# A change to a kernel

A Trainium2 kernel in Tile for eight cores. Each change is traced through the code before it is run; then its result is given, and at the end why.

## The inputs

From the reference program:

~~~python
D_MODEL = 1024
BATCH = 1
SEQ = 1024
DEPTH = 1
ATT_GROUPS = ((128, 1), (512, 4), (2048, 16))
ATT_HEADS_PER_GROUP = 4
ATT_HEADS = ATT_HEADS_PER_GROUP * len(ATT_GROUPS)
ATT_HEAD_DIM = 128
ATT_BLOCK = 128
ATT_W = ATT_HEADS * ATT_HEAD_DIM
ATT_OUT_W = ATT_HEADS_PER_GROUP * ATT_HEAD_DIM
RET_HEADS = 4
RET_QK_DIM = D_MODEL // RET_HEADS
RET_V_DIM = 2 * D_MODEL // RET_HEADS
RET_QK_W = RET_HEADS * RET_QK_DIM
RET_V_W = RET_HEADS * RET_V_DIM
RET_CHUNK = 128
D_FF = 4 * D_MODEL
IN_SPLITS = (ATT_W, ATT_W, ATT_W, RET_QK_W, RET_QK_W, RET_V_W, RET_V_W, D_MODEL, D_MODEL)
IN_W = sum(IN_SPLITS)
EPS = 1e-6
kernel_name = 'hybrid_dilated_attention_retention_block'
_drawn_inputs = setup_float32
def setup_float32(seed: int = 0) -> dict:
    key = jax.random.key(0)
    ks = jax.random.split(key, 14)
    def nrm(k, shape, scale):
        return scale * jax.random.normal(k, shape, jnp.float32)
    return {
        'x': nrm(ks[0], (BATCH, SEQ, D_MODEL), 1.0),
        'norm1_g': 1.0 + nrm(ks[1], (DEPTH, D_MODEL), 0.02),
        'w_in': nrm(ks[2], (DEPTH, D_MODEL, IN_W), D_MODEL ** -0.5),
        'q_norm_g': 1.0 + nrm(ks[3], (DEPTH, ATT_HEADS, ATT_HEAD_DIM), 0.02),
        'k_norm_g': 1.0 + nrm(ks[4], (DEPTH, ATT_HEADS, ATT_HEAD_DIM), 0.02),
        'ret_gn_g': 1.0 + nrm(ks[5], (DEPTH, RET_V_W), 0.02),
        'ret_gn_b': nrm(ks[6], (DEPTH, RET_V_W), 0.02),
        'w_proj_a': nrm(ks[7], (DEPTH, ATT_OUT_W, D_MODEL), ATT_OUT_W ** -0.5),
        'w_proj_b': nrm(ks[8], (DEPTH, RET_V_W, D_MODEL), RET_V_W ** -0.5),
        'w_out': nrm(ks[9], (DEPTH, D_MODEL, D_MODEL), D_MODEL ** -0.5),
        'norm2_g': 1.0 + nrm(ks[10], (DEPTH, D_MODEL), 0.02),
        'w_up': nrm(ks[11], (DEPTH, D_MODEL, D_FF), D_MODEL ** -0.5),
        'w_down': nrm(ks[12], (DEPTH, D_FF, D_MODEL), D_FF ** -0.5),
    }
def setup_float32(seed=0):
    import zlib
    import numpy as np
    out = dict(_drawn_inputs(seed))
    spreads = {}
    factors = {'norm1_g': 3.518,
     'q_norm_g': 8.0,
     'k_norm_g': 8.0,
     'ret_gn_g': 8.0,
     'ret_gn_b': 8.0,
     'norm2_g': 11.417}
    for name, (base, spread) in spreads.items():
        noise = np.random.default_rng([zlib.crc32(name.encode()), seed]).standard_normal(out[name].shape)
        drawn = base * np.exp(spread * noise) if base else spread * noise
        out[name] = jnp.asarray(drawn.astype(out[name].dtype))
    for name, factor in factors.items():
        out[name] = (out[name] * factor).astype(out[name].dtype)
    return out
def setup_inputs():
    return {k: jnp.asarray(v).astype(jnp.bfloat16) for k, v in setup_float32(0).items()}
~~~

## The kernel

This version passes the check below. Parts that the changes do not touch are left out, as marked.

~~~python
import numpy as np
import ml_dtypes
import concourse.bass as bass
from concourse import mybir
BF = mybir.dt.bfloat16
F32 = mybir.dt.float32
ALU = mybir.AluOpType
ACT = mybir.ActivationFunctionType
EPS = 1e-6
P = 128
NEG = -1.0e30
MANUAL = {mybir.EngineType.PE}
LNEXP = "natural_log_exp_and_others"
GROUPS = [list(range(8))]
def input_shard_spec():
    return {}
def _att_bias():
    i = np.arange(128)[:, None].astype(np.float64)
    j = np.arange(128)[None, :].astype(np.float64)
    out = np.zeros((4, 128, 3, 256), np.float32)
    for p in range(4):
        for g, dil in enumerate((1, 4, 16)):
# ... lines 23 to 33 left out
def _ret_table():
    b = np.arange(128)[:, None].astype(np.float64)
    c = np.arange(1024)[None, :].astype(np.float64)
    out = np.zeros((4, 128, 1024), np.float64)
    for p in range(4):
        lg = np.log(1.0 - 2.0 ** (-5.0 - p))
        d = c - b
        out[p] = np.where(d >= 0, np.exp(lg * np.maximum(d, 0.0)), 0.0) / 16.0
    return out.astype(ml_dtypes.bfloat16)
def _consts():
    eye = np.eye(128, dtype=np.float32)
    E = np.zeros((128, 4, 224), np.float32)
    for r in range(4):
        for i in range(r, 128, 4):
            E[i, r, 96 + (i - r) // 4] = 1.0
    H = np.zeros((128, 516), np.float32)
    for l in range(128):
        H[l, 4 * l + 3] = 1.0
    return np.concatenate([eye, E.reshape(128, 896), H], axis=1).astype(ml_dtypes.bfloat16)
def kernel(tc, ins, outs):
# ... lines 54 to 60 left out
    wup_d = ins["w_up"][0].rearrange("(k p) c -> p k c", p=P)
    wdn_d = ins["w_down"][0].rearrange("(k p) c -> p k c", p=P)
# ... lines 63 to 68 left out
    vec, act, pe, pool, sp = nc.vector, nc.scalar, nc.tensor, nc.gpsimd, nc.sync
    def bank(ps, tag, dtype=F32, name=None):
        n = 512 if dtype == F32 else 1024
        return ps.tile([P, n], dtype, tag=tag, name=name or tag)
    with tc.sbuf_pool(name="base", bufs=1, side="left") as base, \
            tc.sbuf_pool(name="wlate", bufs=1, side="left") as wl:
        ident = base.tile([P, 128], BF, name="ident")
        ones = base.tile([P, 128], BF, name="ones")
        sr = base.tile([P, 16, 512], BF, name="sr")
        send = sr[:, 0:8, :]
        recv = sr[:, 8:16, :]
        gat = sr[:].rearrange("p (r a) f -> p r (a f)", a=2)
        x_own = base.tile([P, 1024], BF, name="x_own")
        xT_own = base.tile([P, 8, 128], BF, name="xT_own")
        xg_own = base.tile([P, 8, 128], BF, name="xg_own")
        rB_own = base.tile([P, 128], F32, name="rB_own")
        prow = base.tile([8, 128], BF, name="prow")
        pcol = base.tile([P, 8], F32, name="pcol")
        gBT = base.tile([P, 8, 128], BF, name="gBT")
        g2T = base.tile([P, 8, 128], BF, name="g2T")
# ... lines 89 to 93 left out
        def load_x1():
            for t in range(4, 8):
                sp.dma_start(out=xt[t], in_=x[t * P:(t + 1) * P, :])
# ... lines 97 to 99 left out
        wout = wl.tile([P, 8, 1024], BF, name="wout")
        XT = wl.tile([P, 16, 512], BF, name="XT")
        W3 = wl.tile([P, 24, 512], BF, name="W3")
        wup0 = wl.tile([P, 8, 512], BF, name="wup0")
        wup = [wup0[:], W3[:, 0:8, :], W3[:, 8:16, :], W3[:, 16:24, :], XT[:, 0:8, :], XT[:, 8:16, :]]
        xT = XT[:].rearrange("p (k a) b -> p k (a b)", a=2)
        def w3(a, b, k):
            return W3[:, a:b, :].rearrange("p a b -> p (a b)").rearrange("p (k c) -> p k c", k=k)
        def load_up(i):
            sp.dma_start(out=wup[i], in_=wup_d[:, :, i * 512:(i + 1) * 512])
        right = tc.sbuf_pool(name="wproj", bufs=1, side="right")
        wp = right.__enter__()
        wpa = wp.tile([P, 4, 1024], BF, name="wpa")
        wpb = wp.tile([P, 16, 1024], BF, name="wpb")
        wgb = wp.tile([P, 8, 1024], BF, name="wgb")
        def prefetch():
            sp.dma_start(out=wgb[:], in_=w_in[:, :, 11776:12800])
            sp.dma_start(out=wpa[:], in_=wproja)
            sp.dma_start(out=wpb[:, 0:8, :], in_=wprojb[:, 0:8, :])
            sp.dma_start(out=wpb[:, 8:16, :], in_=wprojb[:, 8:16, :])
            sp.dma_start(out=wout[:], in_=wout_d)
            load_up(0)
        lnexp_after, pre_silu = [], []
        def nosync(later, earlier):
            tc.add_manual_dep(later.ins, earlier.ins.name,
                              mybir.DependencyInfo(mybir.DependencyClass.NoSync, mybir.DependencyReason.DATA), reason="table order")
        def rsqrt(dst, src, bias=0.0):
            a = act.activation(out=dst, in_=src, func=ACT.Ln, bias=bias)
            e = act.activation(out=dst, in_=dst, func=ACT.Exp, scale=-0.5)
            pre_silu.append(e)
            for p_ in lnexp_after:
                nosync(a, p_)
        def x_prep(ps, tag, ss, t, junk):
            tp = bank(ps, tag, BF)
            for k in range(8):
                pe.transpose(tp[:, k * 128:(k + 1) * 128], xt[t][:, k * 128:(k + 1) * 128], ident[:])
            vec.tensor_tensor(out=xT[:, :, t * 128:(t + 1) * 128],
                              in0=tp[:].rearrange("p (k t) -> p k t", k=8), in1=gBT[:], op=ALU.mult)
        def x_sq(ss, t, junk):
            act.activation(out=junk, in_=xt[t], func=ACT.Square, accum_out=ss[:, t:t + 1])
        def drive(units, *steps):
            for u in units:
                u()
                for g in steps:
                    next(g, None)
        def drain(g):
            for _ in g:
                pass
        def warm(ps, tag):
            tp = bank(ps, tag)
            for k in range(32):
                pe.matmul(tp[:, 0:128], lhsT=ones[:], rhs=ones[:], start=True, stop=True)
        def g_prep(ps, tag):
            tp = bank(ps, tag, BF)
            pe.transpose(tp[:, 0:8], prow[0:8, :], ident[0:8, 0:8])
            vec.tensor_copy(out=pcol[:, 0:8], in_=tp[:, 0:8])
            vec.tensor_copy(out=gBT[:], in_=pcol[:, 0:8].unsqueeze(2).to_broadcast([P, 8, 128]))
        def own_prep(ar, ps, tag):
            tp0 = bank(ps, tag, BF)
            pe.transpose(tp0[:, 0:8], prow2[0:8, :], ident[0:8, 0:8])
            g2c = ar.tile([P, 8], F32, name="g2c")
            vec.tensor_copy(out=g2c[:], in_=tp0[:, 0:8])
            pool.tensor_copy(out=g2T[:], in_=g2c[:].unsqueeze(2).to_broadcast([P, 8, 128]))
            tp = bank(ps, tag, BF)
            for k in range(8):
                pe.transpose(tp[:, k * 128:(k + 1) * 128], x_own[:, k * 128:(k + 1) * 128], ident[:])
            vec.tensor_copy(out=xT_own[:].rearrange("p k t -> p (k t)"), in_=tp[:])
            pool.tensor_tensor(out=xg_own[:], in0=xT_own[:], in1=gBT[:], op=ALU.mult)
            so = ar.tile([P, 1], F32, name="so")
            act.activation(out=x_own[:], in_=x_own[:], func=ACT.Square, accum_out=so[:])
            mo = ar.tile([P, 1], F32, name="mo")
            vec.tensor_scalar(out=mo[:], in0=so[:], scalar1=1.0 / 1024, scalar2=EPS, op0=ALU.mult, op1=ALU.add)
            ro = ar.tile([P, 1], F32, name="ro")
            rsqrt(ro[:], mo[:])
            rb = ar.tile([P, 128], BF, name="rbo", bufs=1)
            vec.tensor_scalar(out=rb[:], in0=ones[:], scalar1=ro[:], scalar2=None, op0=ALU.mult)
            yield
            rp = bank(ps, tag)
            pe.matmul(rp[:, 0:128], lhsT=rb[:], rhs=ident[:], start=True, stop=True)
            vec.tensor_copy(out=rB_own[:], in_=rp[:, 0:128])
        prow2 = base.tile([8, 128], BF, name="prow2")
        qrow = base.tile([6, 128], BF, name="qrow")
        def common_loads():
            pool.dma_start(out=prow2[:], in_=ins["norm2_g"][0].rearrange("(k p) -> k p", p=P))
            sp.dma_start(out=x_own[:], in_=x[bass.ds(spid * P, P), :])
        def retention():
            with tc.sbuf_pool(name="ret", bufs=1, side="left") as ar, \
                    tc.sbuf_pool(name="rwork", bufs=2, side="left") as wk_, \
                    tc.psum_pool(name="rps", bufs=1) as ps:
                ss = ar.tile([P, 8], F32, name="ss")
                wq, wk, wv, wg = w3(0, 4, 8), w3(4, 8, 8), W3[:, 8:16, :], W3[:, 16:24, :]
                rt = ar.tile([P, 1024], BF, name="rt")
                gnG = ar.tile([P, 512], BF, name="gnG")
                gnB = ar.tile([P, 512], BF, name="gnB")
                sp.dma_start(out=wq, in_=w_in[:, :, bass.ds(pair * 256 + 4608, 256)])
                sp.dma_start(out=wk, in_=w_in[:, :, bass.ds(pair * 256 + 5632, 256)])
                sp.dma_start(out=wv, in_=w_in[:, :, bass.ds(pair * 512 + 6656, 512)])
# ... lines 197 to 203 left out
                qT = ar.tile([P, 2, 1024], BF, name="qT")
                kT = ar.tile([P, 2, 1024], BF, name="kT")
                v = ar.tile([P, 8, 512], BF, name="v")
                sgt = ar.tile([P, 8, 512], BF, name="sgt")
                G2 = ar.tile([P, 8, 512], BF, name="G2")
                mse = ar.tile([P, 8], F32, name="mse")
                r2 = ar.tile([P, 8], F32, name="r2")
                r1 = ar.tile([P, 8], F32, name="r1")
                epsr = ar.tile([P, 8], F32, name="epsr")
                sT = [ar.tile([P, (8 - j) * 128], BF, name=f"sT{j}") for j in range(8)]
                class PS:
                    def tile(self, shape, dtype, tag=None, name=None):
                        return ps.tile(shape, dtype, tag=tag, name=name, bufs={"tp": 2, "mm": 3, "o": 3}[tag])
# ... lines 217 to 221 left out
                def stats(h):
                    s = slice(4 * h, 4 * h + 4)
                    vec.tensor_scalar(out=mse[:, s], in0=ss[:, s], scalar1=1.0 / 1024, scalar2=EPS, op0=ALU.mult, op1=ALU.add)
                    vec.reciprocal(out=r2[:, s], in_=mse[:, s])
                    rsqrt(r1[:, s], mse[:, s])
                    vec.tensor_scalar(out=epsr[:, s], in0=mse[:, s], scalar1=EPS, scalar2=None, op0=ALU.mult)
                def proj_T(dst, w, h, d):
                    pt = bank(psx, "mm")
                    for k in range(8):
                        pe.matmul(pt[:], lhsT=w[:, k, d * 128:(d + 1) * 128], rhs=xT[:, k, h * 512:(h + 1) * 512],
                                  start=(k == 0), stop=(k == 7))
                    act.copy(out=dst[:, d, h * 512:(h + 1) * 512], in_=pt[:])
                def proj_v(t):
                    pt = bank(psx, "mm")
                    for k in range(8):
                        pe.matmul(pt[:], lhsT=xT[:, k, t * 128:(t + 1) * 128], rhs=wv[:, k, :],
                                  start=(k == 0), stop=(k == 7))
                    act.activation(out=v[:, t, :], in_=pt[:], func=ACT.Copy, scale=r2[:, t:t + 1])
                silus = []
                def proj_g(t):
                    pt = bank(psx, "mm")
                    for k in range(8):
                        pe.matmul(pt[:], lhsT=xT[:, k, t * 128:(t + 1) * 128], rhs=wg[:, k, :],
                                  start=(k == 0), stop=(k == 7))
                    sl = act.activation(out=sgt[:, t, :], in_=pt[:], func=ACT.Silu, scale=r1[:, t:t + 1])
                    silus.append(sl)
                    for p_ in pre_silu:
                        nosync(sl, p_)
                    pool.tensor_tensor(out=G2[:, t, :], in0=sgt[:, t, :], in1=gnB[:], op=ALU.mult)
                    pool.tensor_tensor(out=sgt[:, t, :], in0=sgt[:, t, :], in1=gnG[:], op=ALU.mult)
                def qk(h, j):
                    q0 = max(j, 4 * h) * 128
                    n = (h + 1) * 512 - q0
                    pt = bank(psx, "mm")
                    for d in range(2):
                        pe.matmul(pt[:, 0:n], lhsT=kT[:, d, j * 128:(j + 1) * 128], rhs=qT[:, d, q0:q0 + n],
                                  start=(d == 0), stop=(d == 1))
                    o = q0 - j * 128
                    vec.tensor_tensor(out=sT[j][:, o:o + n], in0=pt[:, 0:n], in1=rt[:, o:o + n], op=ALU.mult)
                def av(i):
                    o = bank(psx, "o")
                    for j in range(i + 1):
                        pe.matmul(o[:], lhsT=sT[j][:, (i - j) * 128:(i - j + 1) * 128], rhs=v[:, j, :],
                                  start=(j == 0), stop=(j == i))
                    st = wk_.tile([P, 6], F32, tag="st", name="st")
                    mv = wk_.tile([P, 2], F32, tag="mv", name="mv")
                    rs = wk_.tile([P, 1], F32, tag="rs", name="rs")
                    nm = wk_.tile([P, 1], F32, tag="nm", name="nm")
                    vec.bn_stats(out=st[:], in_=o[:])
                    vec.bn_aggr(out=mv[:], in_=st[:])
                    rsqrt(rs[:], mv[:, 1:2], epsr[:, i:i + 1])
                    vec.tensor_scalar(out=nm[:], in0=mv[:, 0:1], scalar1=rs[:], scalar2=-1.0, op0=ALU.mult, op1=ALU.mult)
                    nr = wk_.tile([P, 512], BF, tag="nr", name="nr")
                    act.activation(out=nr[:], in_=o[:], func=ACT.Identity, bias=nm[:], scale=rs[:])
                    t1 = wk_.tile([P, 512], BF, tag="t1", name="t1")
                    vec.tensor_tensor(out=t1[:], in0=nr[:], in1=sgt[:, i, :], op=ALU.mult)
                    t2 = wk_.tile([P, 512], BF, tag="t2", name="t2")
                    vec.tensor_tensor(out=t2[:], in0=t1[:], in1=G2[:, i, :], op=ALU.add)
                    def fin():
                        tp = bank(psx, "tp", BF)
                        for c in range(4):
                            pe.transpose(tp[:, c * 128:(c + 1) * 128], t2[:, c * 128:(c + 1) * 128], ident[:])
                        act.copy(out=send[:, i, :], in_=tp[:, 0:512])
                    return fin
                def avs(chunks):
                    f = None
                    for i in chunks:
                        n = av(i)
                        yield
                        if f:
                            f()
                        f = n
                    yield
                    f()
                def junk():
                    return wk_.tile([P, 1024], BF, tag="junk", name="junk")[:]
                def xp(t, sq=True):
                    x_prep(psx, "tp", ss, t, None)
                    if sq:
                        x_sq(ss, t, junk())
                for t in range(4):
                    xp(t)
                drive([lambda d=d: proj_T(qT, wq, 0, d) for d in range(2)])
                stats(0)
                drive([lambda d=d: proj_T(kT, wk, 0, d) for d in range(2)])
                drive([lambda t=t: (proj_v(t), xp(t + 4)) for t in range(4)])
                own = own_prep(wk_, psx, "tp")
                drive([lambda d=d: proj_T(qT, wq, 1, d) for d in range(2)], own)
                stats(1)
                for t in range(8):
                    proj_g(t)
                    if t < 4:
                        qk(0, t)
                load_up(3)
                pre = act.preload_act_table_set(LNEXP)
                for si in silus:
                    nosync(pre, si)
                lnexp_after.append(pre)
                g = avs(range(4))
                drive([lambda d=d: proj_T(kT, wk, 1, d) for d in range(2)], g)
                load_up(1)
                def v_qk(t):
                    proj_v(t)
                    qk(1, 2 * t - 8)
                    qk(1, 2 * t - 7)
                drive([lambda t=t: v_qk(t) for t in range(4, 8)], g)
                drain(g)
                load_up(2)
                drain(avs(range(4, 8)))
                lnexp_after.clear()
                sched.__exit__(None, None, None)
        def attention():
            with tc.sbuf_pool(name="att", bufs=1, side="left") as ar, \
                    tc.sbuf_pool(name="awork", bufs=2, side="left") as wk_, \
                    tc.psum_pool(name="aps", bufs=1) as ps:
                ss = ar.tile([P, 8], F32, name="ss")
                wqk = [w3(2 * n, 2 * n + 2, 8) for n in range(6)]
                wv = w3(12, 18, 8).rearrange("p k (g c) -> p k g c", g=3)
                wga = w3(18, 22, 8)
                bias = ar.tile([P, 3, 256], F32, name="bias")
                cm = ar.tile([P, 1412], BF, name="cm")
                for m, nm in ((0, "q_norm_g"), (1, "k_norm_g")):
                    sp.dma_start(out=qrow[3 * m:3 * m + 3, :],
                                 in_=ins[nm][0].rearrange("(g h) d -> g h d", h=4)[:, bass.ds(pair, 1), :].rearrange("g h d -> (g h) d"))
                for g in range(3):
                    for m in range(2):
# ... lines 348 to 356 left out
                E = cm[:, 0:896].rearrange("p (r c) -> p r c", r=4)
                H = cm[:, 896:1412]
                qT = [ar.tile([P, 1024], BF, name=f"qT{g}") for g in range(3)]
                kT = [ar.tile([P, 1024], BF, name=f"kT{g}") for g in range(3)]
                va = ar.tile([P, 8, 128], BF, name="va")
                vb = ar.tile([P, 8, 256], BF, name="vb")
                mse = ar.tile([P, 8], F32, name="mse")
                r1 = ar.tile([P, 8], F32, name="r1")
                epsr = ar.tile([P, 8], F32, name="epsr")
                hilo = ar.tile([P, 8, 2], BF, name="hilo")
                rS = ar.tile([P, 8], F32, name="rS")
                eB = ar.tile([P, 1024], BF, name="eB")
                rB = ar.tile([P, 1024], F32, name="rB")
                gqk = ar.tile([P, 6], F32, name="gqk")
                class PS:
                    def tile(self, shape, dtype, tag=None, name=None):
                        return ps.tile(shape, dtype, tag=tag, name=name, bufs={"g": 3, "mm": 3, "o": 1, "den": 1}[tag])
                psx = PS()
                sched = tc.manual_schedule(engines=MANUAL)
                sched.__enter__()
                warm(psx, "g")
                g_prep(psx, "g")
                def stats(h):
                    s = slice(4 * h, 4 * h + 4)
                    vec.tensor_scalar(out=mse[:, s], in0=ss[:, s], scalar1=1.0 / 1024, scalar2=EPS, op0=ALU.mult, op1=ALU.add)
                    rsqrt(r1[:, s], mse[:, s])
                    vec.tensor_scalar(out=epsr[:, s], in0=mse[:, s], scalar1=EPS, scalar2=None, op0=ALU.mult)
                    vec.tensor_copy(out=hilo[:, s, 0], in_=r1[:, s])
                    vec.tensor_tensor(out=hilo[:, s, 1], in0=r1[:, s], in1=hilo[:, s, 0], op=ALU.subtract)
                    for src, dst in ((epsr, eB), (r1, rB)):
                        dg = wk_.tile([P, 4, 128], BF, tag="pB", name="dg")
                        vec.tensor_tensor(out=dg[:], in0=ident[:].unsqueeze(1).to_broadcast([P, 4, 128]),
                                          in1=src[:, s].unsqueeze(2).to_broadcast([P, 4, 128]), op=ALU.mult)
                        pb = bank(psx, "g")
                        pe.matmul(pb[:], lhsT=ones[:], rhs=dg[:].rearrange("p a b -> p (a b)"), start=True, stop=True)
                        act.copy(out=dst[:, h * 512:(h + 1) * 512], in_=pb[:])
                def stats_s(h):
                    s = slice(4 * h, 4 * h + 4)
                    pr = bank(psx, "g")
                    for r in range(4):
                        for j in range(4):
                            pe.matmul(pr[:, 2 * r:2 * r + 2], lhsT=E[:, r, 96 - 32 * j:224 - 32 * j], rhs=hilo[:, 4 * h + j, :],
                                      start=(j == 0), stop=(j == 3))
                    vec.tensor_reduce(out=rS[:, s], in_=pr[:, 0:8].rearrange("p (r t) -> p r t", t=2),
                                      axis=mybir.AxisListType.X, op=ALU.add)
                fins = []
                def proj_qk(h, g, m):
# ... lines 404 to 409 left out
                    sq = wk_.tile([P, 512], BF, tag="sq", name="sq")
                    act.activation(out=sq[:], in_=pt[:], func=ACT.Square)
                    def fin():
                        vec.tensor_tensor(out=sq[:], in0=sq[:], in1=eB[:, hs], op=ALU.add)
                        sp_ = bank(psx, "g")
                        pe.matmul(sp_[:], lhsT=ones[:], rhs=sq[:], start=True, stop=True)
                        rr = wk_.tile([P, 512], F32, tag="f", name="rr", bufs=3)
                        act.activation(out=rr[:], in_=sp_[:], func=ACT.Ln, scale=1.0 / 128)
                        act.activation(out=rr[:], in_=rr[:], func=ACT.Exp, scale=-0.5)
                        vec.scalar_tensor_tensor(out=dst[:, hs], in0=pt[:], scalar=gqk[:, 3 * m + g:3 * m + g + 1], in1=rr[:],
                                                 op0=ALU.mult, op1=ALU.mult)
                    fins.append(fin)
                    if len(fins) > 1:
                        fins.pop(0)()
                def tok_s(ap, h, r):
                    return ap[:, h * 512:(h + 1) * 512].rearrange("p (l r) -> p l r", r=4)[:, :, r]
                def proj_va(t):
                    pt = bank(psx, "mm")
                    for k in range(8):
                        pe.matmul(pt[:, 0:128], lhsT=xT[:, k, t * 128:(t + 1) * 128], rhs=wv[:, k, 0, :],
                                  start=(k == 0), stop=(k == 7))
                    act.activation(out=va[:, t, :], in_=pt[:, 0:128], func=ACT.Copy, scale=r1[:, t:t + 1])
                def proj_vb(t):
                    pt = bank(psx, "mm")
                    for k in range(8):
                        pe.matmul(pt[:, 0:256], lhsT=tok_s(xT[:, k, :], t // 4, t % 4), rhs=wv[:, k, 1:3, :].rearrange("p a b -> p (a b)"),
                                  start=(k == 0), stop=(k == 7))
                    act.activation(out=vb[:, t, :], in_=pt[:, 0:256], func=ACT.Copy, scale=rS[:, t:t + 1])
                def soft(h):
                    mA = wk_.tile([P, 4], BF, tag="mA", name="mA")
                    mB = wk_.tile([P, 4], BF, tag="mB", name="mB")
                    sA, sB = [], []
                    for u in range(4):
                        c = 4 * h + u
                        nA = 128 if c == 0 else 256
                        k0 = 0 if c == 0 else (c - 1) * 128
                        pt = bank(psx, "g")
                        pe.matmul(pt[:, 0:nA], lhsT=qT[0][:, c * 128:(c + 1) * 128], rhs=kT[0][:, k0:k0 + nA], start=True, stop=True)
                        s = wk_.tile([P, 256], F32, tag=f"sA{u}", name="sA", bufs=1)
                        vec.tensor_tensor_reduce(out=s[:, 0:nA], in0=pt[:, 0:nA], in1=bias[:, 0, 256 - nA:256], scale=1.0, scalar=NEG,
                                                 op0=ALU.add, op1=ALU.max, accum_out=mA[:, u:u + 1])
                        sA.append((s, nA))
                        nB = 128 * (h + 1)
                        pt = bank(psx, "g")
                        for g in (1, 2):
                            if h == 0:
                                keys = tok_s(kT[g], 0, u)
                            else:
                                keys = kT[g][:].rearrange("p (l r) -> p l r", r=4)[:, :, u]
                            pe.matmul(pt[:, (g - 1) * nB:g * nB], lhsT=tok_s(qT[g], h, u), rhs=keys, start=True, stop=True)
                        s = wk_.tile([P, 512], F32, tag=f"sB{u}", name="sB", bufs=1)
                        vec.tensor_tensor_reduce(out=s[:, 0:2 * nB].rearrange("p (g n) -> p g n", g=2),
                                                 in0=pt[:, 0:2 * nB].rearrange("p (g n) -> p g n", g=2),
                                                 in1=bias[:, 1:3, 256 - nB:256], scale=1.0, scalar=NEG,
                                                 op0=ALU.add, op1=ALU.max, accum_out=mB[:, u:u + 1])
                        sB.append((s, nB))
                        yield
                    yield
                    pm = bank(psx, "g")
                    for r in range(4):
                        for j in range(4):
                            pe.matmul(pm[:, r:r + 1], lhsT=E[:, r, 96 - 32 * j:224 - 32 * j], rhs=mA[:, j:j + 1],
                                      start=(j == 0), stop=(j == 3))
                    for j in range(4):
# ... lines 474 to 477 left out
                    nM = wk_.tile([P, 8], F32, tag="nM", name="nM")
                    vec.tensor_tensor(out=nM[:, 0:4], in0=pm[:, 0:4], in1=mB[:], op=ALU.max)
                    vec.tensor_tensor(out=nM[:, 4:8], in0=pm[:, 4:8], in1=mA[:], op=ALU.max)
                    nN = wk_.tile([P, 8], F32, tag="nN", name="nN")
                    vec.tensor_scalar(out=nN[:], in0=nM[:], scalar1=-1.0, scalar2=None, op0=ALU.mult)
                    yield
                    oT = bank(psx, "o")
                    dn = bank(psx, "den")
                    pts = []
                    for u in range(4):
                        s, nA = sA[u]
                        pA = wk_.tile([P, 256], BF, tag="pA", name="pA")
                        act.activation(out=pA[:, 0:nA], in_=s[:, 0:nA], func=ACT.Exp, bias=nN[:, 4 + u:5 + u])
                        s, nB = sB[u]
                        pB = wk_.tile([P, 512], BF, tag="pB", name="pB")
                        act.activation(out=pB[:, 0:2 * nB], in_=s[:, 0:2 * nB], func=ACT.Exp, bias=nN[:, u:u + 1])
                        tp = bank(psx, "g", BF)
                        n = 0
                        for b in range(nA // 128):
# ... lines 497 to 499 left out
                            pe.transpose(tp[:, n * 128:(n + 1) * 128], pB[:, b * 128:(b + 1) * 128], ident[:])
                            n += 1
                        pT = wk_.tile([P, 768], BF, tag=f"pT{u}", name="pT", bufs=1)
                        vec.tensor_copy(out=pT[:, 0:n * 128], in_=tp[:, 0:n * 128])
                        pts.append((pT, nA // 128, nB // 128))
                        yield
                    for u in range(4):
                        pT, a, _ = pts[u]
                        c = 4 * h + u
                        for b in range(a):
                            kb = c - (a - 1) + b
                            for dst, lhs in ((oT, va[:, kb, :]), (dn, ones[:])):
                                pe.matmul(dst[:, u * 128:(u + 1) * 128], lhsT=lhs, rhs=pT[:, b * 128:(b + 1) * 128],
                                          start=(u == 0 and b == 0), stop=False, skip_group_check=True)
                    yield
                    for u in range(4):
                        pT, a, nb = pts[u]
                        for g in range(2):
                            for b in range(nb):
                                n = a + g * nb + b
                                kt = 4 * b + u if h == 1 else u
                                last = g == 1 and b == nb - 1
                                for dst, lhs in ((oT, vb[:, kt, g * 128:(g + 1) * 128]), (dn, ones[:])):
                                    pe.matmul(dst[:].rearrange("p (l r) -> p l r", r=4)[:, :, u], lhsT=lhs,
                                              rhs=pT[:, n * 128:(n + 1) * 128], start=False, stop=last, skip_group_check=True)
                        yield
                    rc = wk_.tile([P, 512], F32, tag="f", name="rc", bufs=3)
                    act.activation(out=rc[:], in_=dn[:], func=ACT.Ln)
                    act.activation(out=rc[:], in_=rc[:], func=ACT.Exp, scale=-1.0)
                    vec.tensor_tensor(out=send[:, 4 * h:4 * h + 4, 0:128], in0=oT[:].rearrange("p (s t) -> p s t", s=4),
                                      in1=rc[:].rearrange("p (s t) -> p s t", s=4), op=ALU.mult)
                def gate_a(h, j):
                    hs = slice(h * 512, (h + 1) * 512)
                    if True:
                        pt = bank(psx, "mm")
                        for k in range(8):
                            pe.matmul(pt[:], lhsT=wga[:, k, j * 128:(j + 1) * 128], rhs=xT[:, k, hs], start=(k == 0), stop=(k == 7))
                        z = wk_.tile([P, 512], F32, tag="f", name="z", bufs=3)
                        vec.tensor_tensor(out=z[:], in0=pt[:], in1=rB[:, hs], op=ALU.mult)
                        vec.tensor_scalar(out=z[:], in0=z[:], scalar1=-80.0, scalar2=None, op0=ALU.max)
                        act.activation(out=z[:], in_=z[:], func=ACT.Exp, scale=-1.0)
                        act.activation(out=z[:], in_=z[:], func=ACT.Ln, bias=1.0)
                        act.activation(out=send[:, 4 * h:4 * h + 4, 128 + 128 * j:256 + 128 * j],
                                       in_=z[:].rearrange("p (s t) -> p s t", s=4), func=ACT.Exp, scale=-1.0)
                def gq_prep():
                    tp = bank(psx, "g", BF)
                    pe.transpose(tp[:, 0:6], qrow[0:6, :], ident[0:6, 0:6])
                    vec.tensor_scalar(out=gqk[:, 0:3], in0=tp[:, 0:3], scalar1=128.0 ** -0.5, scalar2=None, op0=ALU.mult)
                    vec.tensor_copy(out=gqk[:, 3:6], in_=tp[:, 3:6])
                def xp(t):
                    x_prep(psx, "g", ss, t, None)
                def xs(t):
                    x_sq(ss, t, wk_.tile([P, 1024], BF, tag="f", name="junk", bufs=3)[:])
# ... lines 553 to 564 left out
                proj_vb(0)
                fins.pop(0)()
                xs(4)
                drive([lambda t=t: (proj_vb(t), xs(t + 4)) for t in range(1, 4)], g0)
                drive([lambda t=t: proj_va(t) for t in range(2)], g0)
                stats(1)
                pool.memset(send[:, :, 384:512], 0.0)
                drive([lambda t=t: proj_va(t) for t in range(2, 4)], g0)
                drive([lambda n=n: proj_qk(1, n // 2, n % 2) for n in range(6)], g0)
                drain(g0)
                load_up(1)
                own = own_prep(wk_, psx, "g")
                gate_a(0, 0)
                fins.pop(0)()
                g1 = soft(1)
                drive([lambda n=n: gate_a(n // 2, n % 2) for n in range(1, 4)], g1)
                stats_s(1)
                drive([lambda t=t: proj_vb(t) for t in range(4, 8)] + [lambda t=t: proj_va(t) for t in range(4, 8)], g1, own)
                load_up(2)
                load_up(3)
                drain(g1)
                sched.__exit__(None, None, None)
        with tc.If(pid % 2 == 0) as cmp:
            retention()
        with cmp.Else():
            attention()
        with tc.sbuf_pool(name="post", bufs=1, side="left") as po, tc.psum_pool(name="tps", bufs=8) as tps:
            wup += [po.tile([P, 8, 512], BF, name=f"wup{i}")[:] for i in range(6, 8)]
            wd = [po.tile([P, 32, 512], BF, name="wd0")]
            with tc.manual_schedule(engines={mybir.EngineType.Pool}), \
                    tc.collective(replica_groups=GROUPS, shared_outs=[recv], sems=1) as cc:
                (rsem,) = cc.sems
                inc = cc.remote_dma_broadcast_einops(recv, send, remote_sem=rsem, rearrange="R p S f -> S p R f")
                cc.wait_inc(rsem, inc, acquire=[recv])
                for i in range(4, 8):
                    pool.dma_start(out=wup[i], in_=wup_d[:, :, i * 512:(i + 1) * 512])
                for i in range(2):
                    pool.dma_start(out=wd[0][:, 16 * i:16 * i + 16, :], in_=wdn_d[:, 16 * i:16 * i + 16, 0:512])
            def q4(ap):
                return ap.rearrange("p (c t) -> p c t", c=4)
            sgb = po.tile([P, 8, 128], BF, name="sgb")
            for hb in range(2):
                pt = bank(tps, "t")
                for c in range(4):
# ... lines 609 to 612 left out
                z = po.tile([P, 4, 128], F32, tag="z", name="z")
                vec.tensor_tensor(out=z[:], in0=q4(pt[:]), in1=rB_own[:].unsqueeze(1).to_broadcast([P, 4, 128]), op=ALU.mult)
                act.activation(out=sgb[:, 4 * hb:4 * hb + 4, :], in_=z[:], func=ACT.Sigmoid)
            yT = po.tile([P, 8, 128], BF, name="yT")
            for hb in range(2):
# ... lines 618 to 623 left out
                t1 = po.tile([P, 4, 128], F32, tag="y1", name="y1")
# ... lines 625 to 632 left out
                t2 = po.tile([P, 4, 128], F32, tag="y2", name="y2")
# ... lines 634 to 636 left out
            with tc.sbuf_pool(name="late", bufs=1, side="right") as la:
                wd.append(la.tile([P, 32, 512], BF, name="wd1"))
                for i in range(2):
                    sp.dma_start(out=wd[1][:, 16 * i:16 * i + 16, :], in_=wdn_d[:, 16 * i:16 * i + 16, 512:1024])
                hT = la.tile([P, 32, 128], BF, name="hT")
                x2T = la.tile([P, 8, 128], BF, name="x2T")
                xg2 = la.tile([P, 8, 128], BF, name="xg2")
# ... lines 644 to 655 left out
                o_sb = la.tile([P, 1024], BF, name="o_sb")
                x2 = la.tile([P, 1024], BF, name="x2")
                sq = la.tile([P, 8, 128], BF, name="sq2")
                rr = la.tile([P, 1], F32, name="rr2")
                mm = la.tile([P, 1], F32, name="mm2")
                act.activation(out=sq[:], in_=x2T[:], func=ACT.Square)
                for ub in range(8):
                    pt = bank(tps, "t")
                    for c in range(4):
                        f = 4 * ub + c
                        for k in range(8):
                            pe.matmul(pt[:, c * 128:(c + 1) * 128], lhsT=wup[f // 4][:, k, (f % 4) * 128:(f % 4 + 1) * 128], rhs=xg2[:, k, :],
                                      start=(k == 0), stop=(k == 7))
                    rl = la.tile([P, 512], F32, tag="rl", name="rl", bufs=2)
                    act.activation(out=rl[:], in_=pt[:], func=ACT.Relu)
                    vec.tensor_tensor(out=hT[:, 4 * ub:4 * ub + 4, :], in0=q4(pt[:]), in1=q4(rl[:]), op=ALU.mult)
                    if ub == 1:
                        p2 = bank(tps, "t")
                        for k in range(8):
                            pe.matmul(p2[:, 0:1], lhsT=sq[:, k, :], rhs=ones[:, 0:1], start=(k == 0), stop=(k == 7))
                        vec.tensor_scalar(out=mm[:], in0=p2[:, 0:1], scalar1=1.0 / 1024, scalar2=EPS, op0=ALU.mult, op1=ALU.add)
                        vec.reciprocal(out=rr[:], in_=mm[:])
                        p3 = bank(tps, "t", BF)
                        for k in range(8):
                            pe.transpose(p3[:, k * 128:(k + 1) * 128], x2T[:, k, :], ident[:])
                        act.copy(out=x2[:], in_=p3[:])
                with tc.collective(replica_groups=GROUPS, shared_outs=[gat], sems=5) as cc:
                    for n, (a, b) in enumerate(((0, 256), (256, 512), (512, 768), (768, 896), (896, 1024))):
                        pt = bank(tps, "t")
                        w = wd[a // 512]
                        for f in range(32):
                            pe.matmul(pt[:, 0:b - a], lhsT=hT[:, f, :], rhs=w[:, f, a % 512:a % 512 + b - a], start=(f == 0), stop=(f == 31))
                        vec.scalar_tensor_tensor(out=o_sb[:, a:b], in0=pt[:, 0:b - a], scalar=rr[:], in1=x2[:, a:b], op0=ALU.mult, op1=ALU.add)
                        inc = cc.remote_dma_broadcast_einops(gat[:, :, a:b], o_sb[:, a:b], remote_sem=cc.sems[n], repeat="R p f -> S p R f")
                        cc.wait_inc(cc.sems[n], inc, acquire=[gat[:, :, a:b]])
                        sp.dma_start(out=out[0].rearrange("(r p) f -> p r f", p=P)[:, :, a:b], in_=gat[:, :, a:b])
~~~

## The check

Each version is built for the chip and then run in the instruction-level simulator with its race detector on. The run must end, and the outputs must be finite and agree with the reference within bounds. A version can fail by a data race, a semaphore race, a deadlock, NaN or inf, wrong values, a read of memory that it has not written, or a refusal by the build. The simulator fills memory that was never written with NaN and refuses most reads of bytes that still belong to an earlier tile. Tile gives a tile its slot at its first write; tiles of one tag take their slots in the order in which the code first writes them, while other ready work may be reordered; a deadlock over slots is found when the kernel is built.

## Change 1, to the kernel above

~~~diff
--- before.py
+++ after.py
@@ -123,6 +123,9 @@
         def nosync(later, earlier):
             tc.add_manual_dep(later.ins, earlier.ins.name,
                               mybir.DependencyInfo(mybir.DependencyClass.NoSync, mybir.DependencyReason.DATA), reason="table order")
+        def after(later, earlier):
+            tc.add_manual_dep(later.ins, earlier.ins.name,
+                              mybir.DependencyInfo(mybir.DependencyClass.Sync, mybir.DependencyReason.DATA), reason="queue order")
         def rsqrt(dst, src, bias=0.0):
             a = act.activation(out=dst, in_=src, func=ACT.Ln, bias=bias)
             e = act.activation(out=dst, in_=dst, func=ACT.Exp, scale=-0.5)
@@ -173,6 +176,8 @@
             rsqrt(ro[:], mo[:])
             rb = ar.tile([P, 128], BF, name="rbo", bufs=1)
             vec.tensor_scalar(out=rb[:], in0=ones[:], scalar1=ro[:], scalar2=None, op0=ALU.mult)
+            yield
+            yield
             yield
             rp = bank(ps, tag)
             pe.matmul(rp[:, 0:128], lhsT=rb[:], rhs=ident[:], start=True, stop=True)
@@ -284,15 +289,15 @@
                         act.copy(out=send[:, i, :], in_=tp[:, 0:512])
                     return fin
                 def avs(chunks):
-                    f = None
+                    f = []
                     for i in chunks:
-                        n = av(i)
+                        f.append(av(i))
                         yield
-                        if f:
-                            f()
-                        f = n
-                    yield
-                    f()
+                        if len(f) > (1 if i < 5 else 2):
+                            f.pop(0)()
+                    for n in f:
+                        yield
+                        n()
                 def junk():
                     return wk_.tile([P, 1024], BF, tag="junk", name="junk")[:]
                 def xp(t, sq=True):
@@ -310,14 +315,14 @@
                 stats(1)
                 for t in range(8):
                     proj_g(t)
+                    next(own, None)
                     if t < 4:
                         qk(0, t)
-                load_up(3)
                 pre = act.preload_act_table_set(LNEXP)
                 for si in silus:
                     nosync(pre, si)
                 lnexp_after.append(pre)
-                g = avs(range(4))
+                g = avs(range(8))
                 drive([lambda d=d: proj_T(kT, wk, 1, d) for d in range(2)], g)
                 load_up(1)
                 def v_qk(t):
@@ -325,9 +330,8 @@
                     qk(1, 2 * t - 8)
                     qk(1, 2 * t - 7)
                 drive([lambda t=t: v_qk(t) for t in range(4, 8)], g)
+                load_up(2)
                 drain(g)
-                load_up(2)
-                drain(avs(range(4, 8)))
                 lnexp_after.clear()
                 sched.__exit__(None, None, None)
         def attention():
@@ -374,7 +378,6 @@
                 psx = PS()
                 sched = tc.manual_schedule(engines=MANUAL)
                 sched.__enter__()
-                warm(psx, "g")
                 g_prep(psx, "g")
                 def stats(h):
                     s = slice(4 * h, 4 * h + 4)
@@ -428,13 +431,13 @@
                     for k in range(8):
                         pe.matmul(pt[:, 0:128], lhsT=xT[:, k, t * 128:(t + 1) * 128], rhs=wv[:, k, 0, :],
                                   start=(k == 0), stop=(k == 7))
-                    act.activation(out=va[:, t, :], in_=pt[:, 0:128], func=ACT.Copy, scale=r1[:, t:t + 1])
+                    vec.tensor_scalar(out=va[:, t, :], in0=pt[:, 0:128], scalar1=r1[:, t:t + 1], scalar2=None, op0=ALU.mult)
                 def proj_vb(t):
                     pt = bank(psx, "mm")
                     for k in range(8):
                         pe.matmul(pt[:, 0:256], lhsT=tok_s(xT[:, k, :], t // 4, t % 4), rhs=wv[:, k, 1:3, :].rearrange("p a b -> p (a b)"),
                                   start=(k == 0), stop=(k == 7))
-                    act.activation(out=vb[:, t, :], in_=pt[:, 0:256], func=ACT.Copy, scale=rS[:, t:t + 1])
+                    vec.tensor_scalar(out=vb[:, t, :], in0=pt[:, 0:256], scalar1=rS[:, t:t + 1], scalar2=None, op0=ALU.mult)
                 def soft(h):
                     mA = wk_.tile([P, 4], BF, tag="mA", name="mA")
                     mB = wk_.tile([P, 4], BF, tag="mB", name="mB")
@@ -464,7 +467,6 @@
                                                  op0=ALU.add, op1=ALU.max, accum_out=mB[:, u:u + 1])
                         sB.append((s, nB))
                         yield
-                    yield
                     pm = bank(psx, "g")
                     for r in range(4):
                         for j in range(4):
@@ -503,29 +505,31 @@
                         vec.tensor_copy(out=pT[:, 0:n * 128], in_=tp[:, 0:n * 128])
                         pts.append((pT, nA // 128, nB // 128))
                         yield
-                    for u in range(4):
-                        pT, a, _ = pts[u]
-                        c = 4 * h + u
-                        for b in range(a):
-                            kb = c - (a - 1) + b
-                            for dst, lhs in ((oT, va[:, kb, :]), (dn, ones[:])):
-                                pe.matmul(dst[:, u * 128:(u + 1) * 128], lhsT=lhs, rhs=pT[:, b * 128:(b + 1) * 128],
+                    def acc(dst, lhsA, lhsB):
+                        for u in range(4):
+                            pT, a, _ = pts[u]
+                            c = 4 * h + u
+                            for b in range(a):
+                                pe.matmul(dst[:, u * 128:(u + 1) * 128], lhsT=lhsA(c - (a - 1) + b), rhs=pT[:, b * 128:(b + 1) * 128],
                                           start=(u == 0 and b == 0), stop=False, skip_group_check=True)
-                    yield
-                    for u in range(4):
-                        pT, a, nb = pts[u]
-                        for g in range(2):
-                            for b in range(nb):
-                                n = a + g * nb + b
-                                kt = 4 * b + u if h == 1 else u
-                                last = g == 1 and b == nb - 1
-                                for dst, lhs in ((oT, vb[:, kt, g * 128:(g + 1) * 128]), (dn, ones[:])):
-                                    pe.matmul(dst[:].rearrange("p (l r) -> p l r", r=4)[:, :, u], lhsT=lhs,
-                                              rhs=pT[:, n * 128:(n + 1) * 128], start=False, stop=last, skip_group_check=True)
-                        yield
+                            if u % 2 == 1:
+                                yield
+                        for u in range(4):
+                            pT, a, nb = pts[u]
+                            for g in range(2):
+                                for b in range(nb):
+                                    n = a + g * nb + b
+                                    pe.matmul(dst[:].rearrange("p (l r) -> p l r", r=4)[:, :, u],
+                                              lhsT=lhsB(4 * b + u, g),
+                                              rhs=pT[:, n * 128:(n + 1) * 128], start=False, stop=(g == 1 and b == nb - 1),
+                                              skip_group_check=True)
+                            if u % 2 == 1:
+                                yield
+                    yield from acc(dn, lambda kb: ones[:], lambda kt, g: ones[:])
                     rc = wk_.tile([P, 512], F32, tag="f", name="rc", bufs=3)
                     act.activation(out=rc[:], in_=dn[:], func=ACT.Ln)
                     act.activation(out=rc[:], in_=rc[:], func=ACT.Exp, scale=-1.0)
+                    yield from acc(oT, lambda kb: va[:, kb, :], lambda kt, g: vb[:, kt, g * 128:(g + 1) * 128])
                     vec.tensor_tensor(out=send[:, 4 * h:4 * h + 4, 0:128], in0=oT[:].rearrange("p (s t) -> p s t", s=4),
                                       in1=rc[:].rearrange("p (s t) -> p s t", s=4), op=ALU.mult)
                 def gate_a(h, j):
@@ -577,11 +581,16 @@
                 gate_a(0, 0)
                 fins.pop(0)()
                 g1 = soft(1)
-                drive([lambda n=n: gate_a(n // 2, n % 2) for n in range(1, 4)], g1)
+                gate_a(0, 1)
+                next(g1)
+                gate_a(1, 0)
+                next(g1)
+                next(g1)
+                gate_a(1, 1)
                 stats_s(1)
+                next(g1)
                 drive([lambda t=t: proj_vb(t) for t in range(4, 8)] + [lambda t=t: proj_va(t) for t in range(4, 8)], g1, own)
                 load_up(2)
-                load_up(3)
                 drain(g1)
                 sched.__exit__(None, None, None)
         with tc.If(pid % 2 == 0) as cmp:
@@ -596,10 +605,11 @@
                 (rsem,) = cc.sems
                 inc = cc.remote_dma_broadcast_einops(recv, send, remote_sem=rsem, rearrange="R p S f -> S p R f")
                 cc.wait_inc(rsem, inc, acquire=[recv])
-                for i in range(4, 8):
-                    pool.dma_start(out=wup[i], in_=wup_d[:, :, i * 512:(i + 1) * 512])
-                for i in range(2):
-                    pool.dma_start(out=wd[0][:, 16 * i:16 * i + 16, :], in_=wdn_d[:, 16 * i:16 * i + 16, 0:512])
+                late = [pool.dma_start(out=wup[i], in_=wup_d[:, :, i * 512:(i + 1) * 512]) for i in range(3, 7)]
+            w7 = sp.dma_start(out=wup[7], in_=wup_d[:, :, 7 * 512:8 * 512])
+            after(w7, late[0])
+            for i in range(2):
+                after(sp.dma_start(out=wd[0][:, 16 * i:16 * i + 16, :], in_=wdn_d[:, 16 * i:16 * i + 16, 0:512]), late[0])
             def q4(ap):
                 return ap.rearrange("p (c t) -> p c t", c=4)
             sgb = po.tile([P, 8, 128], BF, name="sgb")
@@ -679,8 +689,8 @@
                         for k in range(8):
                             pe.transpose(p3[:, k * 128:(k + 1) * 128], x2T[:, k, :], ident[:])
                         act.copy(out=x2[:], in_=p3[:])
-                with tc.collective(replica_groups=GROUPS, shared_outs=[gat], sems=5) as cc:
-                    for n, (a, b) in enumerate(((0, 256), (256, 512), (512, 768), (768, 896), (896, 1024))):
+                with tc.collective(replica_groups=GROUPS, shared_outs=[gat], sems=4) as cc:
+                    for n, (a, b) in enumerate(((0, 256), (256, 512), (512, 768), (768, 1024))):
                         pt = bank(tps, "t")
                         w = wd[a // 512]
                         for f in range(32):
~~~

### Trace

1. The diff, in order.
- `after` is a new helper that adds a manual dependency of class `Sync`.
- `own_prep` gains two yields before `rp`, a bank of tag `tp` (retention) or `g` (attention).
- `avs` keeps a list of pending `fin`s, covers chunks 0..7, and touches tags `t2`, `tp`, `o`.
- Retention calls `next(own, None)` in the `proj_g` loop, drops `load_up(3)` and moves `load_up(2)` ahead of `drain(g)`.
- Attention drops `warm`. `proj_va` and `proj_vb` evacuate PSUM on the Vector engine.
- `soft` loses one yield and computes all of `dn`, then `rc`, then all of `oT`.
- The gates interleave with `g1` by hand, and the second `load_up(3)` goes.
- After the exchange, Pool loads `wup[3..6]`; SP loads `wup[7]` and `wd[0]` behind `late[0]`.
- The last collective has four column ranges and four semaphores.

2. `own_prep`. Four `next`s are now needed to finish. In retention the `proj_T(qT, wq, 1, d)` drive gives two, and t=0 and t=1 of the `proj_g` loop give the third and fourth, so `rB_own` is written at t=1. In attention eight units drive it. `rb` has `bufs=1` with one writer, and `rsqrt` still runs in the first `next`, ahead of every Silu, so `pre_silu` holds it. Every path reaches the write of `rB_own`.

3. `avs` by hand.
- i=0: `f=[0]`, no pop. i=1: `[0,1]`, pop 0. Through i=4: `[3,4]`, pop 3.
- i=5: `[4,5]`, limit 2, no pop. i=6: `[4,5,6]`, pop 4. i=7: `[5,6,7]`, pop 5.
- The tail runs 6 and 7, so each chunk's `fin` runs once.

4. Does `t2`, with two slots, deadlock at i=6? `t2(6)` needs the slot of `t2(4)`, whose readers are `fin(4)`'s transposes, and those follow `av(6)`'s matmuls on the manually ordered TensorE. Those matmuls need `sT`, `v` and an `o` bank (three slots; `o(3)` was read by `bn_stats` and `nr`), never `t2(6)`. TensorE therefore reaches `fin(4)`, which needs `t2(4)`, already computable, and a `tp` bank freed by an earlier `act.copy`. Then `t2(6)` gets its slot. For `t2(7)`, `fin(5)` likewise follows `av(7)`, which needs only `o(4)` freed. There is no cycle, only a stall of the Vector write.

5. Does the merged generator read `sT` or `v` early? The nexts run thus: `proj_T` d=0 gives av(0); d=1 gives av(1); `v_qk(4)` gives fin0, av(2); `v_qk(5)` gives fin1, av(3); `v_qk(6)` gives fin2, av(4); `v_qk(7)` gives fin3, av(5). av(4) needs `qk(1,0..4)`; by then `qk(1,0..5)` and `proj_v(4..6)` are traced. av(5) has `qk(1,0..7)`. av(6) and av(7) fall in the drain. The line `qk(1, 2 * t - 7)` settles it.

6. Weight reuse. `load_up(2)` overwrites `W3[:, 8:16]`, retention's `wv`; its last reader `proj_v(7)` is in the drive above. `load_up(1)` overwrites `wq` and `wk` after the last `proj_T`. Attention's `load_up(2)` follows the last `proj_va`. `wup[3]` is `W3[:, 16:24]`: both branches lose its load, and `range(3, 7)` supplies it once after the If. Indices 0..2 come from `load_up`, 3..6 from Pool, 7 from SP; all eight are written before `wup[f // 4]` is read.

7. `va` and `vb`. The input is fp32 PSUM, the output bf16 SBUF, the scalar an fp32 `[P,1]` from `r1` or `rS`. That is one tensor input from PSUM, within the Trainium skill's PSUM rule for the Vector engine. `stats_s(1)` still precedes `proj_vb(4)`. The product is the same as with `ACT.Copy` and a scale.

8. Does `acc` keep the accumulation right? `dn` and `oT` are separate banks of tags `den` and `o`. In each, the first matmul (u=0, b=0) has `start`, clearing the bank's bits; u=1..3 then overwrite clear columns of 128; the strided matmuls add onto columns all written. The Trainium skill's PSUM page allows exactly that. `lhsB(4 * b + u, g)` replaces `kt`: for h=0, `nB=128`, `nb=1`, b=0, so the index is u as before; for h=1 it is unchanged.

9. Are `va` and `vb` written before `oT` reads them? `soft` now yields 4 + 1 + 4 + 4 + 4 = 17 times, and `oT` starts on the 14th `next`. For h=1: four nexts by hand do the scores, eight in the drive reach the third `dn` part, and `oT` is wholly in `drain(g1)`, after every projection. For h=0, the first use was on the 11th `next`; it is now later. Where `g0` starts is left out, but the change only delays these reads.

10. Could `rc`, of tag `f` (three slots), be held into a cycle? It is held across four yields. In `g0` the neighbours may be `proj_qk` fins, each writing one `rr`. Even if slots simply rotated, two `rr` fit and a third would wait for `rc`. Its `pt` would occupy one `mm` bank; the two later units fit the other two, and their `sp_` banks fit tag `g` (three). TensorE would still reach the remaining `oT` matmuls, and the `send` write frees `rc`. In `g1` no `rr` follows, and the three `z` tiles free themselves through their final Exp. This closes.

11. The removed yield puts `pm` straight after the scores; its matmuls wait for `mA` and `mB`, which the Vector engine produces without TensorE's later work. `warm` wrote only a scratch bank that nothing read.

12. The SP loads: can they hang? `w7` and the `wd[0]` loads wait for `late[0]`, a Pool DMA after `cc.wait_inc`. The send data come from the branches, finished before, so no core's send waits on these SP loads. Their destinations are tracked `po` tiles, so Tile orders them against earlier pool contents and against the matmuls. Whether the builder treats a `Sync` manual edge from a DMA specially cannot be seen in the printed code.

13. The last collective: ranges 0, 256, 512, 768 of width 256; `wd[768 // 512]` is `wd[1]`, slice 256:512. Indices n=0..3 match `sems=4`. All 1024 columns are sent, waited for and stored.

14. No fault found. The riskiest access is `t2(6)` with two `fin`s outstanding; it closes because `f.pop(0)()` after `av(6)` depends on nothing that waits for `t2(6)`. The manual `Sync` edges are the remaining doubt. A pass is forecast.

Verdict before the run: it passes the check (chance of passing: 80 in 100).

### Result

The version passed the check.

## Why change 1 passed

A near version read memory that it had not written, or went out of bounds:

~~~text
concourse.bass_interp.WorkerFailure: Worker process crashed during simulation: 1 (exit code 1), 3 (exit code 1), 5 (exit code 1), 7 (exit code 1)
Worker 1 raised RuntimeError: Attempt to read data for sbuf tensor rB_own_115 (id: 12) accessed memory that's uninitialized
(The other workers' errors are in this exception's `raised`, and on stderr.)
~~~

From that version to this one:

~~~diff
--- before.py
+++ after.py
@@ -316,4 +316,5 @@
                 for t in range(8):
                     proj_g(t)
+                    next(own, None)
                     if t < 4:
                         qk(0, t)
~~~

The easiest place to break was `own_prep` in retention. The change adds two `yield`s after `rb`, so three now stand before `rp = bank(ps, tag)`. A generator with three yields needs four `next` calls to reach the last statement, `vec.tensor_copy(out=rB_own[:], in_=rp[:, 0:128])`, which is the only printed write of `rB_own`.

Retention's `drive([... proj_T(qT, wq, 1, d) for d in range(2)], own)` makes two calls, and nothing drains `own`. The added `next(own, None)` in the `proj_g` loop makes the third call at t=0 and the fourth at t=1; the remaining six find the generator exhausted and do nothing.

The near version differs only by lacking that line. Its generator stopped at the second yield on retention cores, so `rB_own` stayed unwritten and the gate's `in1=rB_own[:]...` read it after the join. The message names `rB_own_115` as uninitialized; the rule that unwritten memory may as a rule not be read is the checker's.

Attention drives `own` over eight units, which is enough without the line. The failing workers are 1, 3, 5 and 7, while retention is taken under `pid % 2 == 0`; how workers map to `pid` lies in left-out code. That they are the retention cores follows from the diff: the line that differs stands in the retention arm alone, and attention's arm, the same in both versions, writes `rB_own`.

The trace in hindsight. The forecast was right. Step 2 decided it: it counted four `next` calls, assigned the last two to t=0 and t=1 of the `proj_g` loop, and saw eight units in attention, which is what the near version's failure confirms. Step 9 rested partly on left-out lines for where `g0` starts, and step 10 guessed at `g0`'s neighbours. On step 12's open doubt, the result shows only that the build accepts the `Sync` manual edges from a DMA and that the simulated run does not hang on them. It settles the worries over slots in steps 4 and 10, since a deadlock over slots would have been found at build. Chip behaviour: not run.

To carry over. When yields are added to a generator that is stepped by hand, recount the `next` calls at every call site, in each arm, against yields plus one, and check that the last statement's write still happens before its reader.
